# A change to a kernel

A Trainium2 kernel in Tile. Each change is traced through the code before it is run; then its result is given, and at the end why.

## The inputs

From the reference program:

~~~python
D_MODEL = 1024
BATCH = 1
SEQ = 2048
DEPTH = 1
MIX_WIDTH = D_MODEL
S5_WIDTH = D_MODEL // 4
S5_GROUP_DIM = 16
S5_GROUPS = S5_WIDTH // S5_GROUP_DIM
S5_STATE = 64
SSD_INNER = MIX_WIDTH - S5_WIDTH
SSD_HEAD_DIM = 64
SSD_HEADS = SSD_INNER // SSD_HEAD_DIM
SSD_GROUPS = 4
SSD_HPG = SSD_HEADS // SSD_GROUPS
SSD_STATE = 128
SSD_CONV = 4
SSD_CHUNK = 128
SSD_CONV_DIM = SSD_INNER + 2 * SSD_GROUPS * SSD_STATE
IN_COLS = S5_WIDTH + SSD_INNER + SSD_CONV_DIM + SSD_HEADS
MEM_LEN = 256
XA_HEADS = 4
XA_HEAD_DIM = D_MODEL // XA_HEADS
D_FF = 256 * ((8 * D_MODEL // 3 + 255) // 256)
FFN_CONV = 3
NORM_EPS = 1e-6
kernel_name = "hybrid_s5_ssd_xattn_convffn"
~~~

The reference program's inputs, by name, type and shape:

~~~text
x: float32 [1, 2048, 1024]
mem: float32 [1, 256, 1024]
mix_norm_w: float32 [1, 1024]
w_in: float32 [1, 1024, 2828]
s5_lambda_re: float32 [1, 16, 64]
s5_lambda_im: float32 [1, 16, 64]
s5_log_dt: float32 [1, 16]
s5_b_re: float32 [1, 16, 64, 16]
s5_b_im: float32 [1, 16, 64, 16]
s5_c_re: float32 [1, 16, 16, 64]
s5_c_im: float32 [1, 16, 16, 64]
s5_d: float32 [1, 256]
s5_w_glu: float32 [1, 256, 256]
ssd_conv_w: float32 [1, 4, 1792]
ssd_conv_b: float32 [1, 1792]
ssd_dt_bias: float32 [1, 12]
ssd_a_log: float32 [1, 12]
ssd_d: float32 [1, 12]
ssd_norm_w: float32 [1, 768]
w_out: float32 [1, 1024, 1024]
xa_norm_w: float32 [1, 1024]
mem_norm_w: float32 [1, 1024]
xa_wq: float32 [1, 1024, 1024]
xa_wk: float32 [1, 1024, 1024]
xa_wv: float32 [1, 1024, 1024]
xa_wo: float32 [1, 1024, 1024]
ffn_norm_w: float32 [1, 1024]
ffn_w_up: float32 [1, 1024, 5632]
ffn_conv_w: float32 [1, 3, 2816]
ffn_conv_b: float32 [1, 2816]
ffn_w_down: float32 [1, 2816, 1024]
final_norm_w: float32 [1024]
~~~

## The kernel

This version passes the check below. Parts that the changes do not touch are left out, as marked.

~~~python
from contextlib import ExitStack
import numpy as np
import concourse.bass as bass
import concourse.tile as tile
from concourse import mybir
from concourse.masks import make_identity
F32 = mybir.dt.float32
F32R = mybir.dt.float32r
I32 = mybir.dt.int32
AF = mybir.ActivationFunctionType
ALU = mybir.AluOpType
AX = mybir.AxisListType
P = 128
LOG2E = 1.4426950408889634
ROUND = 12582912.0
def flat(a):
    return a.rearrange("p a b -> p (a b)")
def bcol(a, n):
    return a.rearrange("p (a b) -> p a b", b=1).to_broadcast([a.shape[0], a.shape[1], n])
class Kit:
    def __init__(self, tc, cx, n_t, n_raw):
        self.tc, self.nc = tc, tc.nc
        self.V, self.S, self.G, self.TE = tc.nc.vector, tc.nc.scalar, tc.nc.gpsimd, tc.nc.tensor
        ep = cx.enter_context
        self.cp = ep(tc.tile_pool(name="const", bufs=1))
        self.dp = ep(tc.tile_pool(name="dram", bufs=1, space=bass.MemoryType.DRAM))
        self.rp = ep(tc.tile_pool(name="raw", bufs=n_raw))
        self.tp = ep(tc.tile_pool(name="t", bufs=n_t))
        self.pp = ep(tc.tile_pool(name="ps", bufs=8, space=bass.MemoryType.PSUM))
        self.sm = ep(tc.tile_pool(name="small", bufs=4))
        self.fg, self.bg = [], []
        nc = self.nc
        self.ident = self.cp.tile([P, P], F32, name="ident")
        make_identity(nc, self.ident)
        self.m05 = self.cp.tile([P, 1], F32, name="m05")
        nc.vector.memset(self.m05, -0.5)
    def raw(self, n=1024):
        return self.rp.tile([P, n], F32, tag="raw", name="raw")
    def t(self, dt=F32, n=512, p=P):
        return self.tp.tile([p, n], dt, tag="t", name="t")
    def ps(self):
        return self.pp.tile([P, 512], F32, tag="ps", name="ps")
    def step(self, n=1, m=1):
        for lst, k in ((self.fg, n), (self.bg, m)):
            for _ in range(k):
                while lst:
                    try:
                        next(lst[0])
                        break
                    except StopIteration:
                        lst.pop(0)
    def drain(self, bg=False):
        lst = self.bg if bg else self.fg
        while lst:
            try:
                next(lst[0])
            except StopIteration:
                lst.pop(0)
    def halves(self, src, hi, lo):
        self.S.activation(hi, src, AF.Copy)
        self.V.tensor_tensor(lo, src, hi.bitcast(F32), op=ALU.subtract)
    def split(self, src, n=512):
        hi, lo = self.t(F32R, n), self.t(F32R, n)
        self.halves(src, hi, lo)
        return hi, lo
    def split2(self, raw):
        return [self.split(raw[:, 0:512]), self.split(raw[:, 512:1024])]
    def load(self, src):
        raw = self.raw()
        self.nc.sync.dma_start(out=raw, in_=src)
        return raw
    def load2(self, src):
        return self.split2(self.load(src))
    def mm3(self, out, terms, first=True, last=True):
        n = len(terms)
        for i, (lh, ll, rh, rl) in enumerate(terms):
            self.TE.matmul(out, lh, rh, start=first and i == 0, stop=False)
            self.TE.matmul(out, lh, rl, start=False, stop=False)
            self.TE.matmul(out, ll, rh, start=False, stop=last and i == n - 1)
    def rstd(self, out, ss, scale, eps):
        n = out.shape[1]
        self.V.tensor_scalar(out, ss, scale, eps, op0=ALU.mult, op1=ALU.add)
        self.G.tensor_tensor(out, out, self.m05[:, 0:1].to_broadcast([P, n]), op=ALU.pow)
    def norm(self, x, xs, w):
        ss = self.sm.tile([P, 1], F32, tag="ss", name="ss")
        self.S.activation(xs, x, AF.Square, accum_out=ss)
        self.rstd(ss, ss, 1.0 / 1024, 1e-6)
        self.V.scalar_tensor_tensor(xs, x, ss[:, 0:1], w, op0=ALU.mult, op1=ALU.mult)
    def tr4(self, src, hf):
        p = self.ps()
        for q in range(4):
            c = (hf * 4 + q) * 128
            self.TE.transpose(p[:, q * 128:q * 128 + 128], src[:, c:c + 128], self.ident)
        return p
    def exp(self, pool, x, n, tag):
        V = self.V
        def t(nm, dt=F32):
            return pool.tile([P, n], dt, tag=f"{tag}{nm}", name=f"{tag}{nm}")
        r, kf, p, ki = t("r"), t("k"), t("p"), t("i", I32)
        V.tensor_scalar(r, x, -87.0, 88.0, op0=ALU.max, op1=ALU.min)
        V.tensor_scalar(kf, r, LOG2E, ROUND, op0=ALU.mult, op1=ALU.add)
        V.tensor_scalar(kf, kf, ROUND, None, op0=ALU.subtract)
# ... lines 103 to 105 left out
        V.tensor_tensor(p, p, r, op=ALU.mult)
        for c in (1 / 120., 1 / 24., 1 / 6., 0.5, 1.0):
            V.scalar_tensor_tensor(p, p, c, r, op0=ALU.add, op1=ALU.mult)
        V.tensor_scalar(kf, kf, 127.0, None, op0=ALU.add)
        V.tensor_copy(ki, kf)
        V.tensor_scalar(ki, ki, 23, None, op0=ALU.logical_shift_left)
        V.scalar_tensor_tensor(p, p, 1.0, ki.bitcast(F32), op0=ALU.add, op1=ALU.mult)
        return p
class MixerIn:
    def __init__(self, k, cx, a, dram, T):
        self.k, self.a, self.d, self.T, self.NB = k, a, dram, T, T // 512
        nc, tc, V, G = k.nc, k.tc, k.V, k.G
        ep = cx.enter_context
        def pool(nm, bufs):
# ... lines 120 to 125 stand in the diff
        self.cw = c([P, 14, 5], "cw")
        nc.sync.dma_start(out=self.cw, in_=a["ssd_cw"])
        V.tensor_scalar(self.cw, self.cw, 0.5, None, op0=ALU.mult)
        self.dtb = c([12, 1], "dtb")
        nc.sync.dma_start(out=self.dtb, in_=a["ssd_dtb"])
        self.D, self.nw = c([P, 6], "D"), c([P, 6], "nw")
        nc.sync.dma_start(out=self.D, in_=a["ssd_D"])
        nc.sync.dma_start(out=self.nw, in_=a["ssd_nw"])
        V.tensor_scalar(self.nw, self.nw, 0.5, None, op0=ALU.mult)
        al = c([P, 12], "al")
        G.dma_start(out=al, in_=a["ssd_alog"].partition_broadcast(P))
        self.na = c([P, 12], "na")
        V.tensor_scalar(self.na, k.exp(self.sp, al, 12, "ea"), -1.0, None, op0=ALU.mult)
        self.one = c([P, 1], "one")
        V.memset(self.one, 1.0)
        self.tri = c([P, P], "tri")
        V.memset(self.tri, 1.0)
        G.affine_select(out=self.tri, in_=self.tri, pattern=[[1, P]], compare_op=ALU.is_ge, fill=0.0, base=0, channel_multiplier=-1)
# ... lines 144 to 151 left out
        G.affine_select(out=self.last, in_=self.last, pattern=[[0, P]], compare_op=ALU.is_ge, fill=0.0, base=-127, channel_multiplier=1)
# ... lines 153 to 162 left out
        k.halves(wdr, self.wdh, self.wdl)
# ... lines 164 to 166 left out
        for q in self.pk:
            V.memset(q, 0.0)
        self.prev = [self.u() for i in range(2)]
        for q in self.prev:
            V.memset(q, 0.0)
    def u(self, n=384, dt=F32):
# ... lines 173 to 179 stand in the diff
    def norm1_direct(self):
        k = self.k
        hs = [(k.t(F32R), k.t(F32R)) for _ in range(8)]
        for t in range(4):
            xs = self.norm1(t)
            for hf in range(2):
                p = k.tr4(xs, hf)
                for q in range(4):
                    h, l = hs[hf * 4 + q]
                    s, pq = slice(t * 128, t * 128 + 128), p[:, q * 128:q * 128 + 128]
                    k.halves(pq, h[:, s], l[:, s])
        return hs
    def norm1_rest(self):
        k = self.k
        for t in range(4, self.T // 128):
            xs = self.norm1(t)
            yield
            yield
            ht = k.raw()
            for hf in range(2):
                k.S.activation(ht[:, hf * 512:hf * 512 + 512], k.tr4(xs, hf), AF.Copy)
# ... lines 201 to 211 stand in the diff
        self.fetch()
        p = k.ps()
        for part in range(2):
            h, l = w[part]
            k.mm3(p, [(h[:, q * 128:q * 128 + 128], l[:, q * 128:q * 128 + 128], *hs[part * 4 + q]) for q in range(4)], first=part == 0, last=part == 1)
            k.step()
        return p
    def fetch(self):
        if self.order:
            self.ahead.append(self.k.load2(self.a["w_in"][self.order.pop(0)]))
# ... lines 222 to 233 left out
        k.V.scalar_tensor_tensor(xc, th, 1.0, xc, op0=ALU.add, op1=ALU.mult)
        return xc
    def zgate(self, p, i):
# ... lines 237 to 239 left out
        z = self.zp.tile([P, 512], F32, tag=f"z{i}", name="z")
        k.V.scalar_tensor_tensor(z, th, 1.0, p, op0=ALU.add, op1=ALU.mult)
        return z
    def dtprep(self, hs, b):
        k, V, S, TE = self.k, self.k.V, self.k.S, self.k.TE
        p = k.ps()
        k.mm3(p[0:12, :], [(self.wdh[:, q * 12:q * 12 + 12], self.wdl[:, q * 12:q * 12 + 12], *hs[q]) for q in range(8)])
# ... lines 247 to 249 left out
        pt = k.ps()
        for c in range(4):
            TE.transpose(pt[:, c * 12:c * 12 + 12], df[:, c * 128:c * 128 + 128], k.ident[0:12, 0:12])
# ... lines 253 to 258 left out
        V.tensor_scalar(s, e, 2.0, None, op0=ALU.add)
        V.reciprocal(s, s)
        V.tensor_tensor(s, s, e, op=ALU.mult)
        V.tensor_tensor(s2, s, s, op=ALU.mult)
        V.tensor_scalar(q, s2, 1 / 15., 1 / 13., op0=ALU.mult, op1=ALU.add)
        V.tensor_tensor(q, q, s2, op=ALU.mult)
        for c in (1 / 11., 1 / 9., 1 / 7., 1 / 5., 1 / 3.):
            V.scalar_tensor_tensor(q, q, c, s2, op0=ALU.add, op1=ALU.mult)
        V.scalar_tensor_tensor(q, q, 1.0, s, op0=ALU.add, op1=ALU.mult)
        V.tensor_scalar(v, v, 0.0, None, op0=ALU.max)
        dt, da, acs, hr, nacs, E, cd = sm("dt"), sm("da"), sm("acs"), sm("hr", F32R), sm("nacs"), sm("E"), sm("cd")
        V.scalar_tensor_tensor(dt, q, 2.0, v, op0=ALU.mult, op1=ALU.add)
# ... lines 271 to 276 stand in the diff
        pk = self.pk[b % 2]
        V.tensor_copy(hr, acs)
        V.tensor_copy(pk[:, :, 0:12], r4(hr.bitcast(F32)))
        V.tensor_tensor(pk[:, :, 32:44], r4(acs), r4(hr.bitcast(F32)), op=ALU.subtract)
        yield
        pr = k.ps()
        for c in range(4):
            TE.transpose(pr[0:44, c * 128:c * 128 + 128], pk[:, c, :], k.ident)
        rows = k.t(F32R, p=44)
        S.activation(rows, pr[0:44, :], AF.Copy)
        V.tensor_scalar(nacs, acs, -1.0, None, op0=ALU.mult)
        S.activation(E, acs, AF.Exp)
        pc = k.ps()
        TE.matmul(pc[:, 0:48], self.last, acs, start=True, stop=True)
# ... lines 291 to 293 left out
    def ssd(self, b, pr, dd, xs, Bs, Cs, zs, sqacc):
        k, V, S, G, TE = self.k, self.k.V, self.k.S, self.k.G, self.k.TE
        r6 = lambda a: a.rearrange("p (a b) -> p a b", b=64)
        v6 = lambda a, c: bcol(a[:, c * 12 + pr * 6:c * 12 + pr * 6 + 6], 64)
        L = self.lp.tile([P, 4, 6, P], F32, tag="L", name="L")
        for hh in range(6):
            h = pr * 6 + hh
            p = k.ps()
            TE.matmul(p, self.sel[h], dd["rows"], start=True, stop=False)
# ... lines 303 to 309 stand in the diff
            cs = slice(c * 128, c * 128 + 128)
            px = k.ps()
            for i in range(3):
                TE.transpose(px[:, i * 128:i * 128 + 128], xs[i][:, cs], k.ident)
            xdt, xdd = self.u(), self.u()
            V.tensor_tensor(r6(xdt), r6(px[:, 0:384]), v6(dd["dt"], c), op=ALU.mult)
            V.tensor_tensor(r6(xdd), r6(xdt), L[:, c, :, 127:128].to_broadcast([P, 6, 64]), op=ALU.mult)
            pB = k.ps()
            for i in range(2):
                TE.transpose(pB[:, i * 128:i * 128 + 128], Bs[i][:, cs], k.ident)
            Bt = self.u(256)
            S.activation(Bt, pB[:, 0:256], AF.Copy)
            st[c] = [xdt, xdd, Bt]
        def stage_cb(c):
            cs = slice(c * 128, c * 128 + 128)
            pc = k.ps()
            for i in range(2):
                TE.matmul(pc[:, i * 128:i * 128 + 128], Bs[i][:, cs], Cs[i][:, cs], start=True, stop=True)
            M = [self.u() for _ in range(2)]
            for i in range(2):
                m3 = M[i].rearrange("p (h l) -> p h l", h=3)
                V.tensor_tensor(m3, L[:, c, i * 3:i * 3 + 3, :], pc[:, i * 128:i * 128 + 128].rearrange("p (h l) -> p h l", h=1).to_broadcast([P, 3, P]), op=ALU.mult)
            st[c].append(M)
        def stage_y(c):
            cs = slice(c * 128, c * 128 + 128)
            xdt, xdd, Bt, M = st[c]
            po = k.ps()
            for i in range(2):
                o = slice(i * 192, i * 192 + 192)
                TE.matmul(po[:, o], Cs[i][:, cs], self.prev[pr][:, o], start=True, stop=True)
            yo = self.u()
            V.tensor_tensor(r6(yo), r6(po[:, 0:384]), v6(dd["E"], c), op=ALU.mult)
            pS = k.ps()
            for i in range(2):
                o = slice(i * 192, i * 192 + 192)
                TE.matmul(pS[:, o], Bt[:, i * 128:i * 128 + 128], xdd[:, o], start=True, stop=True)
            np_ = self.u()
            V.tensor_tensor(r6(np_), r6(self.prev[pr]), v6(dd["cd"], c), op=ALU.mult)
            V.tensor_tensor(np_, pS[:, 0:384], np_, op=ALU.add)
            self.prev[pr] = np_
            pd = k.ps()
            for h in range(6):
                o = slice(h * 64, h * 64 + 64)
                TE.matmul(pd[:, o], M[h // 3][:, (h % 3) * 128:(h % 3) * 128 + 128], xdt[:, o], start=True, stop=True)
            V.tensor_tensor(yo, pd[:, 0:384], yo, op=ALU.add)
            st[c] = yo
        def stage_out(c):
            cs = slice(c * 128, c * 128 + 128)
            yo = st.pop(c)
            py = k.ps()
            for i in range(3):
                TE.transpose(py[:, i * 128:i * 128 + 128], yo[:, i * 128:i * 128 + 128], k.ident)
            for i in range(3):
                j = pr * 3 + i
                V.scalar_tensor_tensor(gt[i][:, cs], xs[i][:, cs], self.D[:, j:j + 1], py[:, i * 128:i * 128 + 128], op0=ALU.mult, op1=ALU.add)
                V.tensor_tensor(gt[i][:, cs], gt[i][:, cs], zs[j][:, cs], op=ALU.mult)
# ... lines 366 to 380 left out
        for i in range(3):
            j = pr * 3 + i
            if pr == 0 and i == 0:
                S.activation(sqacc, gt[i], AF.Square)
            else:
                sq = k.t()
                S.activation(sq, gt[i], AF.Square)
# ... lines 388 to 402 stand in the diff
        for pr in range(2):
            one += [2 + pr * 3 + i for i in range(3)] + [8 + pr * 3 + i for i in range(3)]
            for i in range(2):
                one += [14 + pr * 2 + i, 18 + pr * 2 + i]
        self.order, self.ahead = one * self.NB, []
        hs = self.norm1_direct()
        self.fetch()
        self.fetch()
# ... lines 411 to 418 stand in the diff
            for i in range(2):
                p = self.proj(hs, i)
                ut = k.t()
                k.S.activation(ut, p, AF.Copy)
                k.nc.scalar.dma_start(out=self.d["u"][i][:, b * 512:b * 512 + 512], in_=ut)
                next(dtp, None)
            for pr in range(2):
                if b == self.NB - 1 and pr == 1:
                    k.bg.append(last)
                for i in range(3):
                    zs[pr * 3 + i] = self.zgate(self.proj(hs, 2 + pr * 3 + i), pr * 3 + i)
                    next(dtp, None)
                xs = [self.conv(self.proj(hs, 8 + pr * 3 + i), pr * 3 + i) for i in range(3)]
# ... lines 432 to 437 stand in the diff
def s5_setup(k, a, d, up, NJ):
    nc, V, G, TE, S = k.nc, k.V, k.G, k.TE, k.S
    sp = d["s5p"]
    sm = lambda nm, dt=F32: sp.tile([P, 16], dt, tag="5" + nm, name=nm)
    def b16(x, n=16):
        return bcol(x, n)
# ... lines 444 to 446 left out
    G.dma_start(out=ld, in_=a["s5_ldt"].partition_broadcast(P))
# ... lines 448 to 454 left out
    x1, ph, kf = sm("x1"), sm("ph"), sm("kf")
    V.tensor_tensor(x1, lr, dt, op=ALU.mult)
    mag = k.exp(sp, x1, 16, "e2")
    V.tensor_tensor(ph, li, dt, op=ALU.mult)
    yield
    V.tensor_scalar(kf, ph, 0.6366197723675814, ROUND, op0=ALU.mult, op1=ALU.add)
    V.tensor_scalar(kf, kf, ROUND, None, op0=ALU.subtract)
# ... lines 462 to 465 left out
    V.tensor_scalar(k0, ki, 1, None, op0=ALU.bitwise_and)
    V.tensor_scalar(k1, ki, 2, None, op0=ALU.bitwise_and)
# ... lines 468 to 473 left out
    V.tensor_tensor(z, ph, ph, op=ALU.mult)
    V.tensor_scalar(s0, z, -1.9515295891e-4, 8.3321608736e-3, op0=ALU.mult, op1=ALU.add)
    V.tensor_tensor(s0, s0, z, op=ALU.mult)
    V.scalar_tensor_tensor(s0, s0, -1.6666654611e-1, z, op0=ALU.add, op1=ALU.mult)
    V.scalar_tensor_tensor(s0, s0, 1.0, ph, op0=ALU.add, op1=ALU.mult)
    V.tensor_scalar(c0, z, 2.443315711809948e-5, -1.388731625493765e-3, op0=ALU.mult, op1=ALU.add)
    V.tensor_tensor(c0, c0, z, op=ALU.mult)
    V.scalar_tensor_tensor(c0, c0, 4.166664568298827e-2, z, op0=ALU.add, op1=ALU.mult)
    V.scalar_tensor_tensor(c0, c0, -0.5, z, op0=ALU.add, op1=ALU.mult)
    V.tensor_scalar(c0, c0, 1.0, None, op0=ALU.add)
    sn, cs = sm("sn"), sm("cs")
    for out, p0, q0, op in ((sn, s0, c0, ALU.add), (cs, c0, s0, ALU.subtract)):
        V.tensor_tensor(out, p0, even, op=ALU.mult)
        V.tensor_tensor(t1, q0, odd, op=ALU.mult)
        V.tensor_tensor(out, out, t1, op=op)
        V.tensor_tensor(out, out, sg, op=ALU.mult)
# ... lines 490 to 493 left out
    V.tensor_tensor(Xr[:, :, 1], mag, cs, op=ALU.mult)
# ... lines 495 to 500 left out
        V.tensor_tensor(xr, br, ar, op=ALU.mult)
        V.tensor_tensor(t, bi, ai, op=ALU.mult)
        V.tensor_tensor(xr, xr, t, op=ALU.subtract)
        V.tensor_tensor(xi, br, ai, op=ALU.mult)
        V.tensor_tensor(t, bi, ar, op=ALU.mult)
        V.tensor_tensor(xi, xi, t, op=ALU.add)
# ... lines 507 to 514 left out
    V.tensor_tensor(den, lr, lr, op=ALU.mult)
    V.tensor_tensor(t1, li, li, op=ALU.mult)
    V.tensor_tensor(den, den, t1, op=ALU.add)
    V.reciprocal(den, den)
    ar, ai = Xr[:, :, 1], Xi[:, :, 1]
    V.tensor_scalar(a1, ar, 1.0, None, op0=ALU.subtract)
# ... lines 521 to 523 left out
        V.tensor_tensor(out, out, t1, op=op)
        V.tensor_tensor(out, out, den, op=ALU.mult)
    big = lambda nm: sp.tile([P, 16, 16], F32, tag="5" + nm, name=nm)
    b1, b2, Ca, Cb, Ba, Bb = (big(n) for n in ("b1", "b2", "Ca", "Cb", "Ba", "Bb"))
    t2 = up(256).rearrange("p (a b) -> p a b", a=16)
# ... lines 529 to 534 left out
    for out, p0, q0, op in ((Ba, b1, b2, ALU.add), (Bb, b2, b1, ALU.subtract)):
        V.tensor_tensor(out, p0, b16(fr), op=ALU.mult)
        V.tensor_tensor(t2, q0, b16(fi), op=ALU.mult)
        V.tensor_tensor(out, out, t2, op=op)
# ... lines 539 to 546 left out
        V.tensor_tensor(o4, m(A), n(X), op=ALU.mult)
        V.tensor_tensor(w4, m(B), n(Y), op=ALU.mult)
        V.tensor_tensor(o, o, w, op=op)
        return o
    def put(dst, src):
        G.dma_start(out=dst.rearrange("g p n -> p g n"), in_=src.rearrange("p (g n) -> p g n", g=4))
    for q in range(4):
        gs = slice(q * 4, q * 4 + 4)
# ... lines 555 to 560 left out
        p = k.ps()
        for i in range(4):
            g = q * 4 + i
            TE.matmul(p[0:16, i * 128:i * 128 + 16], Ba[:, g, :], Ca[:, g, :], start=True, stop=True)
            TE.matmul(p[0:16, i * 128 + 16:i * 128 + 128], Ba[:, g, :], C1[:, i * 128:i * 128 + 112], start=True, stop=True)
        Ks, td, Tt = k.t(p=16), sp.tile([16, 4, 16], F32, tag="td", name="td"), k.t()
# ... lines 567 to 570 left out
        G.memset(Tt, 0.0)
# ... lines 572 to 579 left out
        for w in range(2):
# ... lines 581 to 585 left out
            p = k.ps()
            for i in range(4):
                TE.transpose(p[:, i * 128:i * 128 + 128], WT[:, i * 128:i * 128 + 128], k.ident)
# ... lines 589 to 593 left out
    V.tensor_tensor(r8, mag, mag, op=ALU.mult)
    V.tensor_tensor(r8, r8, r8, op=ALU.mult)
    V.tensor_tensor(r8, r8, r8, op=ALU.mult)
    nst = NJ.bit_length() - 1
    Er, Ei = (sp.tile([P, nst + 3, 16], F32, tag=n, name=n) for n in ("Er", "Ei"))
    V.tensor_copy(Er[:, 0, :], cs)
# ... lines 600 to 602 left out
        V.tensor_tensor(t1, e, f, op=ALU.mult)
        V.tensor_scalar(Ei[:, q + 1, :], t1, 2.0, None, op0=ALU.mult)
        V.tensor_tensor(t1, e, e, op=ALU.mult)
        V.tensor_tensor(u1, f, f, op=ALU.mult)
# ... lines 607 to 630 left out
def stage_s5(k, a, d, T):
    nc, V, S, G, TE = k.nc, k.V, k.S, k.G, k.TE
    NJ = T // 8
    JH = NJ // 128
    with ExitStack() as cx:
        bp = cx.enter_context(k.tc.tile_pool(name="s5big", bufs=12, reuse_waits="tile"))
        big = lambda: bp.tile([P, 1024], F32, tag="b", name="b")
# ... lines 638 to 641 left out
        for jh in range(JH):
# ... lines 643 to 647 left out
            for s in range(0, 8, 2):
# ... lines 649 to 652 left out
                pv = p.rearrange("p (s h g c) -> p s h g c", s=2, h=2, g=8)
                for gh in range(2):
                    o = ut[jh, gh].rearrange("p (g s c) -> p s g c", g=8, s=8)[:, s:s + 2]
                    if gh:
                        S.activation(o, pv[:, :, gh], AF.Copy)
                    else:
                        V.tensor_copy(o, pv[:, :, gh])
# ... lines 660 to 662 left out
        def load(g):
            tab, ww, cct = k.t(), k.t(n=256), k.t(n=384)
            nc.sync.dma_start(out=tab, in_=d["tab"][g].rearrange("p a b -> p (a b)"))
            nc.sync.dma_start(out=ww, in_=d["ww"][g])
            nc.sync.dma_start(out=cct, in_=d["cct"][g])
            kons[g] = (tab, ww, cct)
        def inp(g):
            p = k.ps()
            for jh in range(JH):
                TE.transpose(p[:, jh * 128:jh * 128 + 128], ut[jh, g // 8][:, (g % 8) * 128:(g % 8) * 128 + 128], k.ident)
            us[g] = k.t(n=NJ)
            S.activation(us[g], p[:, 0:NJ], AF.Copy)
        def state(g):
            tab, ww, _ = kons[g]
            p = k.ps()
            for q in range(2):
                TE.matmul(p[:, q * NJ:q * NJ + NJ], ww[:, q * 128:q * 128 + 128], us[g], start=True, stop=True)
# ... lines 680 to 684 left out
            G.memset(p3[:, :, 0:1], 0.0)
            V.tensor_tensor(p3[:, :, 1:NJ + 1], R.rearrange("p (a j) -> p a j", a=1).to_broadcast([P, 2, NJ]), tab.rearrange("p (a j) -> p a j", a=2), op=ALU.mult)
            vs[g] = p3
        def outp(g):
            _, _, cct = kons.pop(g)
            p3, ug = vs.pop(g), us.pop(g)
            if g % 8 == 0:
                for jh in range(JH):
                    yt[jh, g // 8] = big()
            p = k.ps()
            for jh in range(JH):
                js, o = slice(jh * 128, jh * 128 + 128), p[:, jh * 128:jh * 128 + 128]
                TE.matmul(o, ug[:, js], cct[:, 256:384], start=True, stop=False)
                TE.matmul(o, p3[:, 0, js], cct[:, 0:128], start=False, stop=False)
                TE.matmul(o, p3[:, 1, js], cct[:, 128:256], start=False, stop=True)
# ... lines 700 to 703 left out
        def fin(i):
            for jh in range(JH):
                for b in range(2):
                    gf[i, jh * 2 + b] = k.t()
                for t4 in range(2):
                    p = k.ps()
                    for q in range(4):
                        t = t4 * 4 + q
                        TE.transpose(p[:, q * 128:q * 128 + 128], yt[jh, i][:, t * 128:t * 128 + 128], k.ident)
# ... lines 713 to 716 left out
        load(0)
        load(1)
# ... lines 719 to 723 left out
        for g in range(16):
            if g + 2 < 16:
                load(g + 2)
# ... lines 727 to 736 left out
        for b in range(T // 512):
            gs = [k.split(gf[i, b]) for i in range(2)]
            for o in range(2):
                p = k.ps()
                k.mm3(p, [(wgh[:, q * 256 + o * 128:q * 256 + o * 128 + 128], wgl[:, q * 256 + o * 128:q * 256 + o * 128 + 128], *gs[q]) for q in range(2)])
# ... lines 742 to 744 left out
                G.dma_start(out=d["yT"][b * 4:b * 4 + 4, :, o, :].rearrange("c p n -> p c n"), in_=th.rearrange("p (c n) -> p c n", c=4))
                yield
class Memory:
    def __init__(self, k, a, d):
        self.k, self.a, self.d = k, a, d
    def prep(self):
        k, nc = self.k, self.k.nc
        mw = k.raw()
        k.G.dma_start(out=mw, in_=self.a["mem_norm_w"].partition_broadcast(P))
        self.m = [(k.t(F32R), k.t(F32R)) for _ in range(4)]
        for t in range(2):
            x = k.load(self.a["mem"][t * 128:t * 128 + 128, :])
            xs = k.raw()
            k.norm(x, xs, mw)
            yield
            yield
            for hf in range(2):
                p = k.tr4(xs, hf)
                for q in range(2):
                    h, l = (v.rearrange("p (a m) -> p a m", a=2)[:, :, t * 128:t * 128 + 128] for v in self.m[hf * 2 + q])
                    k.halves(p[:, q * 256:q * 256 + 256].rearrange("p (a m) -> p a m", a=2), h, l)
                yield
    def proj(self, name, n=1):
        k = self.k
        out = [(k.t(F32R), k.t(F32R)) for _ in range(4)]
        for dt in range(8):
            w = k.load2(self.a[name][dt])
            p = k.ps()
            o = p[:, 0:256]
            for part in range(2):
                h, l = w[part]
                terms = []
                for q in range(4):
                    mh, ml = self.m[part * 2 + q // 2]
                    s = slice((q % 2) * 256, (q % 2) * 256 + 256)
                    terms.append((h[:, q * 128:q * 128 + 128], l[:, q * 128:q * 128 + 128], mh[:, s], ml[:, s]))
                k.mm3(o, terms, first=part == 0, last=part == 1)
                k.step(n)
            s = slice((dt % 2) * 256, (dt % 2) * 256 + 256)
            k.halves(o, out[dt // 2][0][:, s], out[dt // 2][1][:, s])
        return out
    def scores(self, K, n=1):
        k = self.k
        for h in range(4):
            W = [k.load2(self.a["wqT"][2 * h + q]) for q in range(2)]
            kh, kl = K[h]
            for f2 in range(4):
                p = k.ps()
                for q in range(2):
                    ft = f2 * 2 + q
                    terms = []
                    for e in range(2):
                        wh, wl = W[e][ft // 4]
                        ws, ks = slice((ft % 4) * 128, (ft % 4) * 128 + 128), slice(e * 256, e * 256 + 256)
                        terms.append((wh[:, ws], wl[:, ws], kh[:, ks], kl[:, ks]))
                    k.mm3(p[:, q * 256:q * 256 + 256], terms)
                go = k.t()
                k.S.activation(go, p, AF.Copy)
                k.nc.scalar.dma_start(out=self.d["G"][f2 * 2:f2 * 2 + 2, :, h * 256:h * 256 + 256].rearrange("a p n -> p a n"), in_=go.rearrange("p (a n) -> p a n", a=2))
                k.step(n)
    def values(self, Vt, n=1):
        k = self.k
        for h in range(4):
            W = [k.load2(self.a["wo"][2 * h + q]) for q in range(2)]
            vh, vl = Vt[h]
            for mt in range(2):
                for nh in range(2):
                    p = k.ps()
                    terms = []
                    for e in range(2):
                        s = slice(e * 256 + mt * 128, e * 256 + mt * 128 + 128)
                        terms.append((vh[:, s], vl[:, s], *W[e][nh]))
                    k.mm3(p, terms)
                    vo = k.t()
# ... lines 819 to 825 stand in the diff
    bp = ep(tc.tile_pool(name="bB", bufs=9, reuse_waits="tile"))
    t2p = ep(tc.tile_pool(name="bT", bufs=10, reuse_waits="tile"))
    big = lambda: bp.tile([P, 1024], F32, tag="b", name="b")
    r2 = lambda: t2p.tile([P, 512], F32R, tag="t2", name="t2")
    gp = ep(tc.tile_pool(name="bG", bufs=8, reuse_waits="tile"))
    xaw, ffw = big(), big()
    G.dma_start(out=xaw, in_=a["xa_norm_w"].partition_broadcast(P))
    G.dma_start(out=ffw, in_=a["ffn_norm_w"].partition_broadcast(P))
    def loadw(src):
        return [k.load2(src[kt]) for kt in range(8)]
    def evac(src):
        out = []
        for hf in range(2):
            p = k.tr4(src, hf)
            h, l = r2(), r2()
            k.halves(p, h, l)
            out.append((h, l))
        return out
    def proj(act, W, nh, kts):
        p = k.ps()
        terms = []
        for kt in kts:
            h, l = act[kt // 4]
            s = slice((kt % 4) * 128, (kt % 4) * 128 + 128)
# ... lines 850 to 890 stand in the diff
        ss, rs = (k.sm.tile([P, 1], F32, tag=n, name=n) for n in ("sq", "rq"))
        S.activation(xs, x, AF.Square, accum_out=ss)
        k.rstd(rs, ss, 256.0 / 1024, 256.0 * 1e-6)
        V.tensor_tensor(xs, x, xaw, op=ALU.mult)
        st[t] = [x, rs, evac(xs)]
    def scores(t, mid=None):
        x, rs, act = st[t]
        pe = big()
        mx, su = (k.sm.tile([P, 4], F32, tag=n, name=n) for n in ("mx", "su"))
        for nh in range(2):
            if nh and mid:
                mid()
            p = proj(act, Gw, nh, range(8))
            m2, s2 = mx[:, 2 * nh:2 * nh + 2], su[:, 2 * nh:2 * nh + 2]
            V.tensor_reduce(m2, p.rearrange("p (a b) -> p a b", a=2), axis=AX.X, op=ALU.max)
            V.tensor_scalar(m2, m2, rs[:, 0:1], -1.0, op0=ALU.mult, op1=ALU.mult)
            for j in range(2):
                h = 2 * nh + j
                S.activation(pe[:, h * 256:h * 256 + 256], p[:, j * 256:j * 256 + 256], AF.Exp, bias=mx[:, h:h + 1], scale=rs[:, 0:1], accum_out=su[:, h:h + 1])
            V.reciprocal(s2, s2)
            for j in range(2):
                h = 2 * nh + j
                V.tensor_scalar(pe[:, h * 256:h * 256 + 256], pe[:, h * 256:h * 256 + 256], su[:, h:h + 1], None, op0=ALU.mult)
        st[t] = [x, pe]
    def turn(t):
        st[t][1] = evac(st[t][1])
    def pv(t, mid=None):
        x, act = st[t]
        for nh in range(2):
            if nh and mid:
                mid()
            s = slice(nh * 512, nh * 512 + 512)
            V.tensor_tensor(x[:, s], proj(act, Vw, nh, range(8)), x[:, s], op=ALU.add)
        G.dma_start(out=d["x2"][t * 128:t * 128 + 128, :], in_=x)
        xs = k.raw()
        k.norm(x, xs, ffw)
        st[t] = [xs]
    def h3(t):
        xs, = st.pop(t)
        ht = big()
        for hf in range(2):
# ... lines 932 to 938 stand in the diff
    for t in range(NT):
        if t + 1 < NT:
            scores(t + 1, lambda: turn(t))
        else:
# ... lines 943 to 956 stand in the diff
    nc.sync.dma_start(out=cw, in_=a["ffn_cw"])
    fw = xp.tile([P, 1024], F32, tag="x", name="fw")
# ... lines 959 to 968 stand in the diff
                    r0 = b * BT + t * 128
                    nc.sync.dma_start(out=acc[t], in_=d["x2"][r0:r0 + 128, :])
# ... lines 971 to 983 stand in the diff
            for s in range(2):
                for h in range(NH):
                    p = ps[s][h] = k.ps()
                    terms = []
                    for kt in range(8):
                        wh, wl = wu[s][kt // 4]
                        c = slice((kt % 4) * 128, (kt % 4) * 128 + 128)
                        terms.append((wh[:, c], wl[:, c], *hs[kt][h]))
                    k.mm3(p, terms)
# ... lines 993 to 998 stand in the diff
                V.tensor_scalar(c, gb[h][:, 2:514], cw[:, i, 2:3], cw[:, i, 3:4], op0=ALU.mult, op1=ALU.add)
                for q in (1, 0):
# ... lines 1001 to 1018 stand in the diff
            S.activation(xs, acc[t], AF.Square, accum_out=ss)
# ... lines 1020 to 1029 stand in the diff
        d = dict(h1T=D([T // 512, P, 4096], "h1T"), G=D([8, P, 1024], "Gd"), VW=D([8, P, 1024], "VWd"), u=D([2, P, T], "ud"),
                 yT=D([T // 128, P, 8, 128], "yTd"), x1=D([T, 1024], "x1d"), x2=D([T, 1024], "x2d"), h3T=D([T // 1024, 8, P, 1024], "h3Td"),
                 tab=D([16, P, 2, NJ], "tabd"), ww=D([16, P, 256], "wwd"), cct=D([16, P, 384], "cctd"),
                 rs=k.cp.tile([P, T // 128], F32, name="rs"), r8=k.cp.tile([P, 16], F32, name="r8"))
        mem = Memory(k, a, d)
        with ExitStack() as c2:
            d["s5p"] = c2.enter_context(tc.tile_pool(name="s5p", bufs=1))
            mix = MixerIn(k, c2, a, d, T)
            k.bg.append(s5_setup(k, a, d, mix.u, NJ))
            mix.run(mem.prep())
# ... lines 1040 to 1054 stand in the diff
    cat = np.concatenate
    tiles = lambda w: w.reshape(8, 128, -1, 128).transpose(2, 1, 0, 3).reshape(-1, 128, 1024)
    rows = lambda w: w.reshape(-1, 128, 1024)
    w, wu = z("w_in"), z("ffn_w_up")
    bre, bim, cre, cim = z("s5_b_re").transpose(1, 0, 2), z("s5_b_im").transpose(1, 0, 2), z("s5_c_re").transpose(2, 0, 1), z("s5_c_im").transpose(2, 0, 1)
    o = dict(
# ... lines 1061 to 1063 left out
        wk=tiles(z("xa_wk")), wv=tiles(z("xa_wv")), wqT=rows(z("xa_wq").T), wo=rows(z("xa_wo")), w_out=rows(z("w_out")),
        w_up=wu.reshape(8, 128, 2, 22, 128).transpose(3, 2, 1, 0, 4).reshape(22, 2, 128, 1024), w_down=rows(z("ffn_w_down")),
        ffn_cw=cat([z("ffn_conv_w"), a["ffn_conv_b"]]).reshape(4, 22, 128).transpose(2, 1, 0),
        ssd_cw=cat([z("ssd_conv_w"), a["ssd_conv_b"]]).reshape(5, 14, 128).transpose(2, 1, 0),
        ssd_dtb=z("ssd_dt_bias")[:, None], ssd_alog=z("ssd_a_log"), ssd_D=np.repeat(z("ssd_d"), 64).reshape(6, 128).T, ssd_nw=z("ssd_norm_w").reshape(6, 128).T,
        s5_lre=cat([z("s5_lambda_re").T] * 2), s5_lim=cat([z("s5_lambda_im").T] * 2), s5_ldt=z("s5_log_dt"),
        s5_b1=cat([bre, bim]), s5_b2=cat([bim, bre]), s5_c1=cat([cre, cim]), s5_c2=cat([cim, cre]), s5_dT=z("s5_d").reshape(16, 16).T,
        w_glu=z("s5_w_glu").reshape(2, 128, 256).transpose(1, 0, 2).reshape(128, 512))
    return {n: np.ascontiguousarray(v) for n, v in o.items()}
def kernel(**inputs):
# ... lines 1074 to 1076 left out
    T = a["x"].shape[0]
# ... lines 1078 to 1080 left out
    out = nc.dram_tensor("out", (T, 1024), F32, kind="ExternalOutput").ap()
    with tile.TileContext(nc) as tc:
        trunk(tc, aps, out, T)
    r = _run(nc, [arrays], core_ids=[0])
    return r.results[0]["out"].reshape(1, T, 1024)
~~~

## The check

Each version is built for the chip and then run in the instruction-level simulator with its race detector on. The run must end, and the outputs must be finite and agree with the reference within bounds. A version can fail by a data race, a semaphore race, a deadlock, NaN or inf, wrong values, a read of memory that it has not written, or a refusal by the build. The simulator fills memory that was never written with NaN and refuses most reads of bytes that still belong to an earlier tile. Tile gives a tile its slot at its first write; tiles of one tag take their slots in the order in which the code first writes them, while other ready work may be reordered; a deadlock over slots is found when the kernel is built. The race detector takes semaphore waits and drains, with what follows from them, as order. Queue order serves between TensorE's matmuls and transposes, except in the row-tile case below; on another engine it does not order a compute instruction's write after an earlier compute instruction's read, whatever the distance. It also counts as data races, when nothing orders them, two engines on one PSUM bank and 32-partition quadrant, reads included; two matmuls from different row tiles of one tiling mode into one bank and quadrant; and two Pool instructions in which different Q7 cores both read or both write the same 16 partitions, the cores being counted from each operand's start partition. A wait on an engine's compute instruction covers its earlier compute instructions. Most reads of SBUF or PSUM bytes last written under another tensor's name are refused, padding included.

## Change 1, to the kernel above

~~~diff
--- before.py
+++ after.py
@@ -120,6 +120,10 @@
             return ep(tc.tile_pool(name="a" + nm, bufs=bufs, reuse_waits="tile"))
         self.cp, self.up, self.zp, self.sp, self.lp = pool("C", 1), pool("U", 15), pool("Z", 1), pool("S", 2), pool("L", 1)
         cp = self.cp
+        x3 = flat(self.lp.tile([P, 4, 6, P], F32, tag="L", name="L").rearrange("p c h l -> p c (h l)"))
+        self.x0 = [x3[:, 0:1024], x3[:, 1024:2048], x3[:, 2048:3072], k.raw()]
+        for t in range(4):
+            nc.sync.dma_start(out=self.x0[t], in_=a["x"][t * 128:t * 128 + 128, :])
         c = lambda shape, nm, dt=F32: cp.tile(shape, dt, name=nm)
         self.xw = k.raw()
         G.dma_start(out=self.xw, in_=a["mix_norm_w"].partition_broadcast(P))
@@ -173,7 +177,7 @@
         return self.up.tile([P, n], dt, tag="u", name="u")
     def norm1(self, t):
         k = self.k
-        x = k.load(self.a["x"][t * 128:t * 128 + 128, :])
+        x = self.x0[t] if t < 4 else k.load(self.a["x"][t * 128:t * 128 + 128, :])
         xs = k.raw()
         k.norm(x, xs, self.xw)
         return xs
@@ -201,11 +205,8 @@
                 yield
             b, o = divmod(t * 128, 512)
             k.nc.scalar.dma_start(out=self.d["h1T"][b].rearrange("p (a n) -> p a n", a=8)[:, :, o:o + 128], in_=ht.rearrange("p (a n) -> p a n", a=8))
-    def load_h(self, b):
-        hs = []
-        for c in range(4):
-            hs += self.k.load2(self.d["h1T"][b][:, c * 1024:c * 1024 + 1024])
-        return hs
+    def fetch_h(self, b):
+        return [self.k.load(self.d["h1T"][b][:, c * 1024:c * 1024 + 1024]) for c in range(4)]
     def proj(self, hs, i):
         k = self.k
         w = self.ahead.pop(0)
@@ -271,6 +272,8 @@
         r4 = lambda a: a.rearrange("p (a b) -> p a b", b=12)
         V.tensor_tensor(r4(da), r4(dt), self.na.rearrange("p (a b) -> p a b", a=1).to_broadcast([P, 4, 12]), op=ALU.mult)
         yield
+        yield
+        yield
         pa = k.ps()
         TE.matmul(pa[:, 0:48], self.tri, da, start=True, stop=True)
         V.tensor_copy(acs, pa[:, 0:48])
@@ -303,7 +306,8 @@
             TE.matmul(p, self.idr, self.mask, start=False, stop=True)
             for c in range(4):
                 S.activation(L[:, c, hh, :], p[:, c * 128:c * 128 + 128], AF.Exp, bias=dd["nacs"][:, c * 12 + h:c * 12 + h + 1])
-            yield
+            if hh % 2:
+                yield
         gt = [k.t() for _ in range(3)]
         st = {}
         def stage_in(c):
@@ -388,15 +392,18 @@
                 V.tensor_tensor(sqacc, sqacc, sq, op=ALU.add)
             S.activation(gt[i], gt[i], AF.Copy, scale=self.nw[:, j:j + 1])
             k.nc.scalar.dma_start(out=self.d["yT"][b * 4:b * 4 + 4, :, 2 + j, :].rearrange("c p n -> p c n"), in_=gt[i].rearrange("p (c n) -> p c n", c=4))
-            yield
+        yield
         if pr == 1:
-            for _ in range(4):
-                yield
-            pq = k.ps()
-            for c in range(4):
-                TE.matmul(pq[:, c:c + 1], sqacc[:, c * 128:c * 128 + 128], self.one, start=True, stop=True)
-            k.rstd(self.d["rs"][:, b * 4:b * 4 + 4], pq[:, 0:4], 0.25 / 768, 1e-6)
-            yield
+            k.bg.insert(0, self.ssq(b, sqacc))
+    def ssq(self, b, sqacc):
+        k = self.k
+        yield
+        yield
+        pq = k.ps()
+        for c in range(4):
+            k.TE.matmul(pq[:, c:c + 1], sqacc[:, c * 128:c * 128 + 128], self.one, start=True, stop=True)
+        k.rstd(self.d["rs"][:, b * 4:b * 4 + 4], pq[:, 0:4], 0.25 / 768, 1e-6)
+        yield
     def run(self, last):
         k = self.k
         one = [0, 1]
@@ -411,8 +418,9 @@
         k.bg.insert(0, self.norm1_rest())
         for b in range(self.NB):
             if b:
-                hs = self.load_h(b)
-            sqacc = self.zp.tile([P, 512], F32, tag="sqa", name="sqa")
+                hs = [pair for raw in hraw for pair in k.split2(raw)]
+                k.step(4)
+            sqacc = self.zp.tile([P, 512], F32, tag="sqa", name="sqa", bufs=2)
             zs = [None] * 6
             dtp = self.dtprep(hs, b)
             next(dtp)
@@ -432,6 +440,8 @@
                 Bs, Cs = [], []
                 for i in range(2):
                     Bs.append(self.conv(self.proj(hs, 14 + pr * 2 + i), 6 + pr * 2 + i))
+                    if pr == 1 and i == 1 and b + 1 < self.NB:
+                        hraw = self.fetch_h(b + 1)
                     Cs.append(self.conv(self.proj(hs, 18 + pr * 2 + i), 10 + pr * 2 + i))
                 k.drain()
                 k.fg.append(self.ssd(b, pr, self.dd, xs, Bs, Cs, zs, sqacc))
@@ -819,7 +829,7 @@
                     k.S.activation(vo, p, AF.Copy)
                     k.nc.scalar.dma_start(out=self.d["VW"][2 * h + mt][:, nh * 512:nh * 512 + 512], in_=vo)
                     k.step(n)
-def stage_b(k, cx, a, d, T, BT=1024):
+def stage_b(k, cx, a, d, T, early, BT=1024):
     nc, tc, V, S, G = k.nc, k.tc, k.V, k.S, k.G
     NT = T // 128
     ep = cx.enter_context
@@ -850,41 +860,8 @@
             terms.append((h[:, s], l[:, s], *W[kt][nh]))
         k.mm3(p, terms)
         return p
-    W = loadw(a["w_out"])
-    ys = {}
-    def yprep(t):
-        raw = k.load(d["yT"][t].rearrange("p a b -> p (a b)"))
-        act = []
-        for hf in range(2):
-            h, l = r2(), r2()
-            k.halves(raw[:, hf * 512:hf * 512 + 512], h, l)
-            act.append((h, l))
-        x = big()
-        nc.sync.dma_start(out=x, in_=a["x"][t * 128:t * 128 + 128, :])
-        ys[t] = (act, x)
-    yprep(0)
-    yprep(1)
+    st = {}
     Gw = []
-    for t in range(NT):
-        if t + 2 < NT:
-            yprep(t + 2)
-        act, x = ys.pop(t)
-        for nh in range(2):
-            s = slice(nh * 512, nh * 512 + 512)
-            p2 = proj(act, W, nh, range(2, 8))
-            p1 = proj(act, W, nh, [0, 1])
-            V.scalar_tensor_tensor(x[:, s], p2, d["rs"][:, t:t + 1], x[:, s], op0=ALU.mult, op1=ALU.add)
-            V.scalar_tensor_tensor(x[:, s], p1, 0.5, x[:, s], op0=ALU.mult, op1=ALU.add)
-        G.dma_start(out=d["x1"][t * 128:t * 128 + 128, :], in_=x)
-        if t >= NT - 8:
-            kt = t - (NT - 8)
-            raw, pair = k.load(d["G"][kt]), []
-            for nh in range(2):
-                h, l = (gp.tile([P, 512], F32R, tag="g", name="g") if kt >= 6 else k.t(F32R) for _ in range(2))
-                k.halves(raw[:, nh * 512:nh * 512 + 512], h, l)
-                pair.append((h, l))
-            Gw.append(pair)
-    st = {}
     def prep(t):
         x, xs = big(), k.raw()
         nc.sync.dma_start(out=x, in_=d["x1"][t * 128:t * 128 + 128, :])
@@ -932,7 +909,41 @@
             S.activation(ht[:, hf * 512:hf * 512 + 512], k.tr4(xs, hf), AF.Copy)
         b, o = divmod(t * 128, BT)
         nc.scalar.dma_start(out=d["h3T"][b].rearrange("kt p n -> p kt n")[:, :, o:o + 128], in_=ht.rearrange("p (a n) -> p a n", a=8))
-    prep(0)
+    W = loadw(a["w_out"])
+    ys = {}
+    def yprep(t):
+        raw = k.load(d["yT"][t].rearrange("p a b -> p (a b)"))
+        act = []
+        for hf in range(2):
+            h, l = r2(), r2()
+            k.halves(raw[:, hf * 512:hf * 512 + 512], h, l)
+            act.append((h, l))
+        x = big()
+        nc.sync.dma_start(out=x, in_=a["x"][t * 128:t * 128 + 128, :])
+        ys[t] = (act, x)
+    yprep(0)
+    yprep(1)
+    for t in range(NT):
+        if t + 2 < NT:
+            yprep(t + 2)
+        act, x = ys.pop(t)
+        for nh in range(2):
+            s = slice(nh * 512, nh * 512 + 512)
+            p2 = proj(act, W, nh, range(2, 8))
+            p1 = proj(act, W, nh, [0, 1])
+            V.scalar_tensor_tensor(x[:, s], p2, d["rs"][:, t:t + 1], x[:, s], op0=ALU.mult, op1=ALU.add)
+            V.scalar_tensor_tensor(x[:, s], p1, 0.5, x[:, s], op0=ALU.mult, op1=ALU.add)
+        G.dma_start(out=d["x1"][t * 128:t * 128 + 128, :], in_=x)
+        if t == NT - 2:
+            prep(0)
+        if t >= NT - 8:
+            kt = t - (NT - 8)
+            raw, pair = k.load(d["G"][kt]), []
+            for nh in range(2):
+                h, l = (gp.tile([P, 512], F32R, tag="g", name="g") if kt >= 6 else k.t(F32R) for _ in range(2))
+                k.halves(raw[:, nh * 512:nh * 512 + 512], h, l)
+                pair.append((h, l))
+            Gw.append(pair)
     scores(0)
     Vw = loadw(d["VW"])
     prep(1)
@@ -943,14 +954,19 @@
             turn(t)
         if t >= 1:
             h3(t - 1)
+        if t == NT - 1:
+            early()
         pv(t, (lambda: prep(t + 2)) if t + 2 < NT else None)
-    h3(NT - 1)
-def stage_c(k, cx, a, d, out, T, NF=22, BT=1024, GR=2):
+    return lambda: h3(NT - 1)
+def early_c(k, a, d):
+    hs = [k.load2(d["h3T"][0, kt]) for kt in range(8)]
+    return hs, [k.load2(a["w_up"][0, s]) for s in range(2)]
+def stage_c(k, cx, a, d, out, T, first, tail, NF=22, BT=1024, GR=2):
     nc, tc, V, S, G = k.nc, k.tc, k.V, k.S, k.G
-    NH, NT = BT // 512, BT // 128
+    NH, NT, NB = BT // 512, BT // 128, T // BT
     ep = cx.enter_context
     xp = ep(tc.tile_pool(name="cX", bufs=NT + 1, reuse_waits="tile"))
-    t2p = ep(tc.tile_pool(name="cT", bufs=12, reuse_waits="tile"))
+    t2p = ep(tc.tile_pool(name="cT", bufs=18, reuse_waits="tile"))
     cp = ep(tc.tile_pool(name="cC", bufs=1, reuse_waits="tile"))
     t2 = lambda n=512, dt=F32: t2p.tile([P, n], dt, tag="t2", name="t2")
     cw = cp.tile([P, NF, 4], F32, name="cw")
@@ -959,10 +975,11 @@
     G.dma_start(out=fw, in_=a["final_norm_w"].partition_broadcast(P))
     halo = cp.tile([P, NF, 2], F32, name="halo")
     V.memset(halo, 0.0)
-    for b in range(T // BT):
-        hs = [k.load2(d["h3T"][b, kt]) for kt in range(8)]
+    hs, wu = first
+    for b in range(NB):
         acc = [None] * NT
-        def down(grp):
+        def down(ids, acts):
+            wd = [k.load2(a["w_down"][i]) for i in ids]
             for t in range(NT):
                 if acc[t] is None:
                     acc[t] = xp.tile([P, 1024], F32, tag="x", name="acc")
@@ -971,13 +988,11 @@
                 s = slice((t % 4) * 128, (t % 4) * 128 + 128)
                 for nh in range(2):
                     p = k.ps()
-                    k.mm3(p, [(ah[t // 4][0][:, s], ah[t // 4][1][:, s], *wd[nh]) for ah, wd in grp])
+                    k.mm3(p, [(ah[t // 4][0][:, s], ah[t // 4][1][:, s], *w[nh]) for ah, w in zip(acts, wd)])
                     o = acc[t][:, nh * 512:nh * 512 + 512]
                     V.tensor_tensor(o, p, o, op=ALU.add)
-        pend, cur = None, []
+        pend, ids, acts = [], [], []
         for i in range(NF):
-            wu = [k.load2(a["w_up"][i, s]) for s in range(2)]
-            wd = k.load2(a["w_down"][i])
             ps = [[None] * NH for _ in range(2)]
             gb = [t2(514) for _ in range(NH)]
             act = []
@@ -993,6 +1008,11 @@
                     if s == 0:
                         G.tensor_copy(gb[h][:, 0:2], halo[:, i, :] if h == 0 else gb[h - 1][:, 512:514])
                         S.activation(gb[h][:, 2:514], p, AF.Copy)
+            if tail:
+                tail()
+                tail = None
+            if i + 1 < NF:
+                wu = [k.load2(a["w_up"][i + 1, s]) for s in range(2)]
             G.tensor_copy(halo[:, i, :], gb[NH - 1][:, 512:514])
             for h in range(NH):
                 c = t2()
@@ -1001,18 +1021,22 @@
                     V.scalar_tensor_tensor(c, gb[h][:, q:q + 512], cw[:, i, q:q + 1], c, op0=ALU.mult, op1=ALU.add)
                 S.activation(c, c, AF.Silu)
                 V.tensor_tensor(c, c, ps[1][h], op=ALU.mult)
-                ah, al = k.t(F32R), k.t(F32R)
+                ah, al = t2(dt=F32R), t2(dt=F32R)
                 k.halves(c, ah, al)
                 act.append((ah, al))
-            cur.append((act, wd))
+            ids.append(i)
+            acts.append(act)
             if pend:
-                down(pend)
-                pend = None
-            if len(cur) == GR:
-                pend, cur = cur, []
-        for grp in (pend, cur):
-            if grp:
-                down(grp)
+                down(*pend)
+                pend = []
+            if len(ids) == GR:
+                pend, ids, acts = (ids, acts), [], []
+        if b + 1 < NB:
+            hs = [k.load2(d["h3T"][b + 1, kt]) for kt in range(8)]
+            wu = [k.load2(a["w_up"][0, s]) for s in range(2)]
+        for grp in (pend, (ids, acts)):
+            if grp and grp[0]:
+                down(*grp)
         for t in range(NT):
             xs = k.raw()
             ss = k.sm.tile([P, 1], F32, tag="ss", name="ss")
@@ -1020,10 +1044,10 @@
             k.rstd(ss, ss, 1.0 / 1024, 1e-6)
             V.scalar_tensor_tensor(xs, acc[t], ss[:, 0:1], fw, op0=ALU.mult, op1=ALU.mult)
             r0 = b * BT + t * 128
-            nc.sync.dma_start(out=out[r0:r0 + 128, :], in_=xs)
+            G.dma_start(out=out[r0:r0 + 128, :], in_=xs)
 def trunk(tc, a, out, T):
     with ExitStack() as cx:
-        k = Kit(tc, cx, 58, 4)
+        k = Kit(tc, cx, 57, 4)
         nc = k.nc
         D = lambda shape, nm: k.dp.tile(shape, F32, name=nm)
         NJ = T // 8
@@ -1040,15 +1064,18 @@
             k.drain(bg=True)
             K = mem.proj("wk")
             k.drain()
+            k.drain(bg=True)
         k.fg.append(stage_s5(k, a, d, T))
         Vt = mem.proj("wv", 2)
         mem.scores(K, 2)
         mem.values(Vt, 2)
         k.drain()
         with ExitStack() as c2:
-            stage_b(k, c2, a, d, T)
+            got = []
+            tail = stage_b(k, c2, a, d, T, lambda: got.append(early_c(k, a, d)))
+            tail()
         with ExitStack() as c2:
-            stage_c(k, c2, a, d, out, T)
+            stage_c(k, c2, a, d, out, T, got[0], None)
 def layout(inp):
     a = {n: np.asarray(v) for n, v in inp.items()}
     z = lambda n: a[n][0]
~~~

### Trace

1. Hunks in order.
- a. `x3` takes a tile of tag "L" (pool aL, 1 slot); `x0[3]` is a `k.raw()` tile (tag "raw", 4 slots); four loads of `x`.
- b. `norm1` reads `x0[t]` for t<4.
- c. `load_h` becomes `fetch_h`: four raw loads, no split.
- d. Two more yields in `dtprep`.
- e. Fewer yields in the head loop of `ssd`.
- f. The tail of `ssd` becomes `ssq`, queued on `k.bg`; one "ps" tile, writes `d["rs"]`.
- g. `hs` is split from `hraw`, `k.step(4)`, tag "sqa" gets `bufs=2`.
- h. `fetch_h(b+1)` placed between the last two projections.
- i. `stage_b` reordered: `prep(0)` at t=14, `early()` at t=15, `h3(15)` returned as `tail`.
- j. `stage_c`: pool cT 12 to 18, `wd` loaded in `down`, `act` moved to "t2", early `hs`/`wu` loads, output DMA on GpSimd.
- k. Pool "t" 58 to 57, one more `k.drain(bg=True)`.

2. Hunks a, b: does "raw" run out at the start? First writes: `x0[3]` (slot 1, read at t=3), `self.xw` (slot 2), possibly `wdr` (its pool is left out; released after `k.halves`). `norm1(0)` takes only `xs`, which `tr4` releases without another raw tile. At most x0[3], xw, wdr, xs: 4 of 4. The "L" slot passes to the first `ssd` after `norm1(2)`, which needs nothing from `ssd`. Each third of `x3` is loaded before it is read, and `ssd` writes `L[:, c, hh, :]` for all c, hh before its reads. Closed.

3. How long does `self.xw` hold its slot? Until the last `norm1` in `norm1_rest`, t=15. Each trip has four yields (two, then one per hf), so 12 trips need 48 background steps. Each `proj` calls `k.step()` twice; block 0 has 2+2×10=22 projections, 44 steps. Fetch point h comes after projection 21, so after 42 steps.

4. State of `norm1_rest` after 42 steps, if it has the head of `k.bg` (`k.bg.insert(0, self.norm1_rest())`). Steps 1 to 40 cover t=4..13, the store of each trip falling into the next step. Step 41 stores t=13 and runs `norm1(14)`: x loaded and consumed, `xs` written, yield. Step 42 passes the second yield. So `xs` of t=14 is written but its readers `k.tr4(xs, hf)` are not traced yet. Does `ssq` shift this? It is inserted only when pr==1, and `ssd(0,1)` is appended after the block. No shift in block 0. `k.drain()` touches `fg` only. The left-out `conv` and `zgate` lines are not seen to step.

5. Live raw tiles at the fetch for b=0: `self.xw` (still read by `norm1(15)`), `xs` of t=14. Two slots are free. `fetch_h(1)` writes four tiles H0..H3 in order, and their readers are `k.split2(raw)` at the top of b=1. H0 and H1 take the free slots. H2 needs xw, xs14, H0 or H1 released.

6. Follow each release.
- H0: its split needs four "t" tiles, and those are first written in code order, after all "t" tiles written in projection 22 and its `conv`.
- Projection 22 calls `self.fetch()`: `load2` takes a raw tile W, written after H3 in tag order, and splits it into "t" tiles that come before the `hs` tiles in tag order.
- So the split of H0 waits on the split of W, which waits on the load of W, which waits on H3 and H2 having slots. H0..H3 cannot be released before W holds a slot: five tiles at once, in four slots.
- This holds even with xw and xs gone. `self.order` is `one * self.NB`, 88 entries; at projection 22 of b=0 the fetch pops entry 24, so `if self.order:` is true. It is true for b=1 and b=2 also.

7. Check the order within `proj`: `w = self.ahead.pop(0)`, `self.fetch()`, then matmuls. The call `hraw = self.fetch_h(b + 1)` precedes `Cs.append(self.conv(self.proj(hs, 18 + ...` in the diff. Trace order of raw first writes is H0, H1, H2, H3, W. Trace order of "t" first writes is W's four halves, then H0's halves. Does `split` use another tag? `hi, lo = self.t(F32R, n), self.t(F32R, n)` with `tag="t"` for both W and H. The cycle: W.load needs a release among H0..H3 (or xw, xs); H release needs H halves; H halves follow W halves; W halves read W.

8. Can xw or xs14 give way instead? The release of xs14 needs `tr4`, whose PSUM tile and TensorE work need no raw slot, so xs14 can free one slot: H2 gets it. xw is released only after `norm1(15)`, whose x load and `xs` are raw tiles written after W (steps 43, 44 write `ht`; `norm1(15)` is step 45, in `k.step(4)` at b=1). So xw stays, H3 gets no slot, and W none. Slots: xw, H0, H1, H2, all waiting. The cycle is closed for b=0 with one tile to spare, and it depends only on tag order, which the scheduler does not change. `trunk` keeps `Kit(tc, cx, 57, 4)`, so the raw count is 4.

9. Remaining places, briefly.
- h1T[1] covers t=4..7, stored by step 17, before the fetch at 42. Written first.
- d: `dtprep` now has two more yields; calls are `next(dtp)`, 2 more in the u loop and 3 in pr=0, six before `self.dd` is read. The full yield count lies partly in left-out lines. A stale or missing `self.dd` would matter only if six calls do not reach the end: seen yields are 3+1 plus those hidden. Undecided.
- f, g: `sqacc` of block b lives into b+1, two slots cover it; `k.drain(bg=True)` runs the last `ssq` before `stage_b` reads `d["rs"]`.
- i: `prep(0)` reads x1 rows 0..127, stored at t=0. `early_c` reads h3T[0], t=0..7, stored. "t" demand at t=15: Vw 32 tiles, Gw 24 in "t" released after `scores(15)`, `early` wants 32+8=40 while Vw is live until `pv(15)`: 72 > 57, but `pv(15)` writes no "t" tile. It does write `xs = k.raw()`, after the early raw loads; the Vw readers are the projections before it, so Vw is released without that tile. This resolves.
- j: live "t2": pending acts 8, current 8 being made, gb 2, c 1. At odd i: pend cleared at even i, so 4 + gb 2 + c + 4. At even i: 8 + 2 + 1 + 4 = 15 of 18. Fits. "t": hs 32, wu 16, wd 8 = 56 of 57; at block end the new `hs` reuses the finished one's slots. Fits.
- Space: +6×2080 B for cT in `stage_c`, sqa +2 KiB against about −2 KiB in "t". The total cannot be formed from the printed lines.

10. Weighing. The slot cycle of steps 6 to 8 is certain on every schedule, arises in block 0 of the mixer, and is found when the kernel is built. The open points (yield count, SBUF total in `stage_c`) are possible only. The forecast is a deadlock over the "raw" slots, between `fetch_h` and the next `self.fetch()`.

Verdict before the run: it deadlocks (chance of passing: 10 in 100).

### Result

The version deadlocked.

~~~text
DeadlockException: Deadlock detected!
Tile td_3120 (needed by I-3123, InstTensorTensor from kernel.py::578) is waiting for a slot of tag 'td' (without tag= or offset=, a tile's tag is its name) of pool 's5p' (bufs=1); all of that tag's slots are held by td_2695.
Tile raw_1841 (needed by I-1842, InstDMACopy from kernel.py::70) is waiting for a slot of tag 'raw' (without tag= or offset=, a tile's tag is its name) of pool 'raw' (bufs=4); all of that tag's slots are held by raw_116, raw_1835, raw_1837, raw_1839.
If the tiles on a line above must be live at the same time, raise bufs= for their tag or give some of them another tag.
  line 1109, in kernel: with tile.TileContext(nc) as tc:
~~~

## Trying a fix

Steps 6 to 8 found it. raw_1841 is H3; raw_1835, raw_1837 and raw_1839 are H0 to H2, and raw_116 is `self.xw`. The td_3120 line is likely a consequence. The repair writes W before H0 to H3, so `fetch_h(b + 1)` moves behind that projection.

~~~diff
--- before.py
+++ after.py
@@ -441,7 +441,7 @@
                 for i in range(2):
                     Bs.append(self.conv(self.proj(hs, 14 + pr * 2 + i), 6 + pr * 2 + i))
+                    Cs.append(self.conv(self.proj(hs, 18 + pr * 2 + i), 10 + pr * 2 + i))
                     if pr == 1 and i == 1 and b + 1 < self.NB:
                         hraw = self.fetch_h(b + 1)
-                    Cs.append(self.conv(self.proj(hs, 18 + pr * 2 + i), 10 + pr * 2 + i))
                 k.drain()
                 k.fg.append(self.ssd(b, pr, self.dd, xs, Bs, Cs, zs, sqacc))
~~~

No printed raw tile is now first written between H3 and the splits. In block 0 `self.xw` and the `ht` of t=14 hold two slots; H0 and H1 take the others, and their splits free them for H2 and H3. The splits' "t" slots need no later raw tile. The risks are older: hidden yields in `dtprep`, SBUF space in `stage_c`, and a separate fault behind the td line. They leave a pass likely. Chance of passing: 76 in 100.

The patched version passed the check.

The run confirms that writing the projection's weight tile before the four prefetched tiles cures the fault; the patched version was not run on a chip. The prefetch stays ahead of `k.drain()` but now stands after the block's last projection in the code. In block 0 at least one of its four loads still waits for a split, since `self.xw` keeps its slot. H2 need not be a second one: the store of the `ht` of t=14 reads none of the four tiles and may free a slot for H2 before any split. The other hunks passed only together, so none is proven alone. No other printed place needs the mend.

## Why change 1 failed

The deciding rule is Tile's: tiles of one tag are first written in code order, and a slot passes on when its tile's last reader is done. Before the change, `load_h` called `load2`, which wrote each tile's halves before the next load, so one free "raw" slot was enough.

On a chip. The build stops while the instructions are being ordered, so no program exists and nothing reaches a chip.

The trace in hindsight. Steps 6 and 7 supplied the cycle, and step 8 forecast the holders that the message lists.

The patched version's pass shows, for the check, that none of the points left open at steps 2, 4 and 9 brings a fault: the pool of `wdr`, the left-out `conv` and `zgate`, the yield count of `dtprep`, the SBUF total, and the resolution of 72 "t" tiles against 57. The wait on `td` went with the first fault, which bears out that it was a consequence. The trace named no second fault, and the run showed none.

To carry over. When a prefetch separates loads from the instructions that release their tiles, count that tag's slots against the prefetched tiles, the long-lived holders and every tile of the tag written in between. Then check whether the releasing instructions wait, for data or for their place in another tag's order, on work that needs one of those slots. Without a wait of any kind on such work, too few slots only delay the loads, as in the patched version.
